# A change to a kernel

A Trainium2 kernel in Tile. Each change is traced through the code before it is run; then its result is given, and at the end why.

## The inputs

From the reference program:

~~~python
D_MODEL = 1024
BATCH = 1
SEQ = 256
DEPTH = 1
MIX_WIDTH = D_MODEL
MLA_WIDTH = MIX_WIDTH // 2
RET_WIDTH = MIX_WIDTH - MLA_WIDTH
MLA_HEADS = 4
MLA_NOPE_DIM = 128
MLA_ROPE_DIM = 64
MLA_QK_DIM = MLA_NOPE_DIM + MLA_ROPE_DIM
MLA_V_DIM = MLA_WIDTH // MLA_HEADS
MLA_Q_RANK = 256
MLA_KV_RANK = 128
Q_BLOCK = 128
RET_HEADS = 4
RET_HEAD_DIM = RET_WIDTH // RET_HEADS
RET_CHUNK = 128
MEM_TOKENS = 256
CROSS_HEADS = 4
CROSS_HEAD_DIM = D_MODEL // CROSS_HEADS
N_GROUPS = 4
EXPERTS_PER_GROUP = 8
N_EXPERTS = N_GROUPS * EXPERTS_PER_GROUP
TOP_K = 2
EXPERT_FF = 256
ROPE_BASE = 10000.0
EPS = 1e-6
NEG_INF = -1e30
IN_SPLITS = (MLA_Q_RANK, MLA_KV_RANK, MLA_ROPE_DIM, RET_WIDTH, RET_WIDTH, RET_WIDTH, RET_WIDTH)
IN_COLS = sum(IN_SPLITS)
DEPTH_2 = 2
HEAD_DIM = 64
FOX_HEADS = 8
FOX_WIDTH = FOX_HEADS * HEAD_DIM
POOL_GROUPS = 4
POOL_WINDOWS = (2, 4, 8, 16)
POOL_WIDTH = D_MODEL - FOX_WIDTH
POOL_GROUP_DIM = POOL_WIDTH // POOL_GROUPS
RWKV_HEADS = D_MODEL // HEAD_DIM
def setup_inputs(seed=0):
    out = dict(first_inputs(seed))
    for name, value in second_inputs(seed + 1).items():
        if name != "x":
            out[name + "_2"] = value
    return out
def setup_inputs(seed=0):
    import zlib
    import numpy as np
    out = dict(_drawn_inputs(seed))
    spreads = {}
    factors = {'mla_q_norm_g': 7.082,
     'mla_kv_norm_g': 8.0,
     'mla_q_qk_g': 8.0,
     'mla_k_qk_g': 8.0,
     'ret_gn_g': 13.815,
     'cross_norm_g': 8.0,
     'mem_norm_g': 4.01,
     'cross_q_qk_g': 4.271,
     'cross_k_qk_g': 4.673,
     'hy_f_bias_2': 21.808,
     'hy_q_gain_2': 118.944,
     'hy_k_gain_2': 123.4,
     'rw_k_k_2': 200.0,
     'rw_ln_b_2': 200.0,
     'moe_norm_g': 8.0,
     'router_b_group': 8.0,
     'router_b_expert': 8.0,
     'ffn_norm_2': 3.246,
     'hy_pool_scale_2': 33.063,
     'rw_w0_2': 3.654,
     'rw_w1_2': 8.0,
     'rw_w2_2': 8.0,
     'rw_a0_2': 2.776,
     'rw_a1_2': 3.354,
     'rw_a2_2': 3.321,
     'rw_k_a_2': 20.662,
     'rw_r_k_2': 2.979,
     'rw_ln_w_2': 44.842}
    for name, (base, spread) in spreads.items():
        noise = np.random.default_rng([zlib.crc32(name.encode()), seed]).standard_normal(out[name].shape)
        drawn = base * np.exp(spread * noise) if base else spread * noise
        out[name] = __import__('jax').numpy.asarray(drawn.astype(out[name].dtype))
    for name, factor in factors.items():
        out[name] = (out[name] * factor).astype(out[name].dtype)
    return out
~~~

## The kernel

This version passes the check below. Parts that the changes do not touch are left out, as marked.

~~~python
import math
from contextlib import ExitStack, contextmanager
from itertools import chain
import numpy as np
import concourse.bass as bass
import concourse.tile as tile
from concourse import mybir
F32 = mybir.dt.float32
F32R = mybir.dt.float32r
I32 = mybir.dt.int32
U32 = mybir.dt.uint32
AF = mybir.ActivationFunctionType
ALU = mybir.AluOpType
AX = mybir.AxisListType
PSUM = bass.MemoryType.PSUM
P = 128
D = 1024
T = 256
NEG = -1e30
EPS = 1e-6
NRAW = 5
# ... lines 22 to 31 stand in the diff
    f32 = np.float32
    i = np.arange(P)
    causal = np.where(i[None, :] <= i[:, None], 0.0, NEG)
    inv = [np.power(10000.0, -np.arange(n, dtype=np.float64) / n).astype(f32) for n in (32, 64)]
    c["base"] = np.concatenate([np.eye(P), causal, np.tile(np.concatenate(inv)[None, :], (P, 1))], axis=1).astype(f32)
    j, t = np.arange(P)[:, None], np.arange(T)[None, :]
    ret = []
    for h in range(4):
        lg = math.log1p(-(2.0 ** (-5 - h)))
        ret.append(np.where(t >= j, np.exp((t - j) * lg) * (128 ** -0.5), 0.0))
# ... lines 42 to 45 left out
    tt = np.arange(T)
# ... lines 47 to 87 left out
def pack(inp):
# ... lines 89 to 92 left out
    g, u, d = (np.asarray(inp[f"expert_w_{n}"])[0] for n in ("gate", "up", "down"))
    up = np.stack([a.reshape(8, 2, 2, 8, P, 256) for a in (g, u)], axis=5).transpose(0, 3, 1, 4, 2, 5, 6).reshape(8, 16, P, CW)
# ... lines 95 to 102 left out
class Feat:
    def __init__(self, b, nk, tag, bufs, pool=None):
        self.h = []
        for k in range(0, nk, 4):
            n = min(4, nk - k)
            self.h.append(
                [
                    (pool or b.pp).tile([P, n * T], F32R, tag=tag if tag == "k4" else f"{tag}{s}", bufs=bufs or 2, name=b.nm(tag)).rearrange("p (k c) -> p k c", k=n)
                    for s in range(2)
                ]
            )
    def k(self, k, lo=0, hi=T):
        return [self.h[k // 4][s][:, k % 4, lo:hi] for s in range(2)]
    def blk(self, k, n, lo=0, hi=T):
        return [self.h[k // 4][s][:, k % 4 : k % 4 + n, lo:hi] for s in range(2)]
# ... lines 118 to 120 left out
    def k(self, k, lo=0, hi=T):
        return [self.h[k // 4][:, k % 4, s, lo:hi] for s in range(2)]
# ... lines 123 to 126 left out
        self.f, self.k0 = f, k0
    def k(self, k, lo=0, hi=T):
        return self.f.k(self.k0 + k, lo, hi)
class Norm:
# ... lines 131 to 134 left out
    def half(self, c):
        b = self.b
        for i in range(2 * c, 2 * c + 2):
# ... lines 138 to 141 left out
            for k in range(2):
                f1, f2 = self.f.k(2 * i + k)
                src = ps[:, k * T : (k + 1) * T]
# ... lines 145 to 147 left out
        self.last = i_.ins, j_.ins
# ... lines 149 to 164 left out
class Block:
    def __init__(self, ctx, tc, I, C, out, dbg=None, phases="ABCDEFG"):
        self.ctx, self.tc, self.nc, self.I, self.C, self.out = ctx, tc, tc.nc, I, C, out
# ... lines 168 to 170 left out
        self.wp = e(tc.tile_pool(name="wp", bufs=1))
# ... lines 172 to 176 left out
        self.n2, self.n4, self.nf, self.nw, self.sw = 8, 4, 4, 3, 1024
# ... lines 178 to 182 left out
        if "A" in phases or "B" in phases:
            with tc.tile_pool(name="pM", bufs=1, reuse_waits="tile") as self.pm:
                if "A" in phases:
                    self.n2, self.nw, self.sw = 6, 4, 512
                    with tc.tile_pool(name="pA", bufs=1, reuse_waits="tile") as self.pp:
                        x = self.phase_a(x, "B" in phases)
                    self.dump("xA", x)
                if "B" in phases:
# ... lines 191 to 195 left out
                    with tc.tile_pool(name="pB", bufs=1, reuse_waits="tile") as self.pp:
# ... lines 197 to 199 left out
        if "C" in phases:
# ... lines 201 to 203 left out
            with tc.tile_pool(name="pC", bufs=1, reuse_waits="tile") as self.pp:
# ... lines 205 to 211 left out
        self.n2, self.nf, self.nw, self.sw = 8, 4, 3, 1024
        for l, (a, b) in enumerate(("DE", "FG")):
            self.ffn_pool = None
            if a in phases:
                with tc.tile_pool(name="p" + a, bufs=1, reuse_waits="tile") as self.pp:
# ... lines 217 to 231 left out
    def right(self, name):
        return self.tc.tile_pool(name=name, bufs=1, side="right", reuse_waits="tile")
    def nm(self, s="t"):
        self.n += 1
        return f"{s}_{self.n}"
    def t(self, shape, tag, bufs=1, dt=F32):
        pool = self.small if shape[-1] * (shape[1] if len(shape) > 2 else 1) <= 32 else self.side or self.pp
        return pool.tile(list(shape), dt, tag=tag, bufs=bufs, name=self.nm(tag))
    def s2(self, n, p=P):
        return self.pp.tile([P, 512], F32, tag="s2", bufs=self.n2, name=self.nm("s2"))[:p, :n]
    def s4(self, n, p=P):
        return self.pp.tile([P, 1024], F32, tag="s4", bufs=self.n4, name=self.nm("s4"))[:p, :n]
    def psa(self, w=512):
        return self.pa.tile([P, 512], F32, tag="acc", name=self.nm("acc"))[:, :w]
    def psb(self, w=512, p=P):
        return self.pb.tile([P, 512], F32, tag="ps", name=self.nm("ps"))[:p, :w]
# ... lines 248 to 253 left out
    def mm(self, out, lhsT, rhs, start, stop):
        return self.nc.tensor.matmul(out, lhsT, rhs, start=start, stop=stop, skip_group_check=True)
    def mm3(self, out, a, b, start, stop):
        self.mm(out, a[0], b[0], start, False)
        self.mm(out, a[0], b[1], False, False)
        self.mm(out, a[1], b[0], False, stop)
    def tr(self, out, in_):
        k = in_.shape[0]
        self.nc.tensor.transpose(out, in_, self.ident[:k, :k])
    def act(self, out, in_, func=AF.Copy, **kw):
        self.nc.scalar.activation(out, in_, func, **kw)
    def tt(self, out, a, b, op):
        self.nc.vector.tensor_tensor(out, a, b, op)
    def stt(self, out, a, s, b, op0=ALU.mult, op1=ALU.mult):
        self.nc.vector.scalar_tensor_tensor(out, a, s, b, op0, op1)
    def ts(self, out, a, s1, s2=None, op0=ALU.mult, op1=None):
# ... lines 270 to 281 left out
    def split(self, src, tag="f", bufs=2):
        shape = list(src.shape)
# ... lines 284 to 291 left out
    def split_to(self, a, b, src, sub=None):
        i = self.nc.scalar.copy(a, src)
        j = (sub or self.nc.vector).tensor_tensor(b, src, a.bitcast(F32), ALU.subtract)
        self.last_split = i.ins, j.ins
    @contextmanager
    def behind(self, *ins):
        with ExitStack() as s:
            for i in ins:
                s.enter_context(self.tc.issue_after(i))
            yield
# ... lines 302 to 305 left out
    def wchunk(self, w, k0, nk, c0, ncol):
        if (k0, nk, c0, ncol) in self.early:
            return self.early.pop((k0, nk, c0, ncol))
        r = self.wp.tile([P, CW], F32, tag="w", bufs=NRAW, name=self.nm("w"))
        r = r[:, : nk * ncol].rearrange("p (k c) -> p k c", k=nk)
        ins = self.nc.sync.dma_start(r, w[k0 * P : (k0 + nk) * P, c0 : c0 + ncol].rearrange("(k p) c -> p k c", p=P))
        if self.ahead < 18:
            with self.behind(ins.ins):
                self.load_experts(1)
        return r
    def wsplit(self, r):
        nk, ncol = r.shape[1], r.shape[2]
        step = max(1, self.sw // ncol)
        out = []
        for k0 in range(0, nk, step):
            n = min(step, nk - k0)
            w = max(self.sw, ncol)
            ab = [
                (self.sp or self.pp).tile([P, w], F32R, tag=f"w{s}", bufs=self.nw, name=self.nm("ws"))[: r.shape[0], : n * ncol].rearrange("p (k c) -> p k c", k=n)
                for s in (1, 2)
            ]
            self.split_to(*ab, r[:, k0 : k0 + n, :], self.sub)
            out += [[ab[0][:, j, :], ab[1][:, j, :]] for j in range(n)]
        return out
    def lin_tm_g(self, f, w, c0, ncol, nk, evac, ts=(0, 1)):
        ps = {t: self.psa(ncol) for t in ts}
        step = min(nk, CW // ncol)
        for k0 in range(0, nk, step):
            kk = min(step, nk - k0)
            w12 = self.held.get((k0, c0)) or self.wsplit(self.wchunk(w, k0, kk, c0, ncol))
            for k in range(kk):
                for t in ts:
                    self.mm3(
                        ps[t],
                        f.k(k0 + k, t * P, (t + 1) * P),
                        w12[k],
                        k0 + k == 0,
                        k0 + k == nk - 1,
                    )
            if k0 + step >= nk:
                for late in [evac(t, ps[t]) for t in ts]:
                    if late:
                        late()
            yield
    def lin_tm(self, *a):
        for _ in self.lin_tm_g(*a):
# ... lines 352 to 355 left out
        for _ in range(n):
# ... lines 357 to 372 left out
        at = 0
# ... lines 374 to 385 left out
    def to_fm(self, src, nk, f, t, k0=0):
# ... lines 387 to 393 left out
    def new_f(self, nk=8, tag="f", bufs=None):
        return Feat(self, nk, tag, bufs or self.nf)
# ... lines 396 to 413 left out
        ps = self.psb(T)
# ... lines 415 to 427 left out
        sq = self.s2(512).rearrange("p (h w) -> p h w", h=H)
# ... lines 429 to 442 left out
        kk = self.s2(2 * n).rearrange("p (t n) -> p t n", t=2)
        self.ts(kk, ang, 1.0 / (2 * math.pi))
        magic = 12582912.0
        self.ts(kk, kk, magic, op0=ALU.add)
        self.ts(kk, kk, magic, op0=ALU.subtract)
# ... lines 448 to 476 left out
    def softmax(self, ps, n, H, scale, diag=None):
# ... lines 478 to 488 left out
        nm = self.t([P, 8], "nmx", 4)[:, :H]
# ... lines 490 to 494 left out
        rc = self.t([P, 8], "rc", 4)[:, :H]
# ... lines 496 to 499 left out
    def phase_a(self, x, with_memory):
        nc, I = self.nc, self.I
        rows = self.vec_b(I["rowA"], 1280, "rowA")
        gq, gkv, gqq, gkk, gg = (rows[:, a:b] for a, b in ((0, 256), (256, 384), (384, 576), (576, 768), (768, 1280)))
        f, rx, _ = self.norm_fm([x[:, 0, :], x[:, 1, :]], self.col["attn_norm_g"])
# ... lines 505 to 507 left out
        W = I["w_in"][0]
# ... lines 509 to 553 left out
        mix = self.mla(cb, fc, gqq, gkk)
# ... lines 555 to 560 left out
    def lin_res(self, f, w, x, after=None, parts=((0, (0, 1), 0), (1, (0, 1), 1))):
# ... lines 562 to 572 left out
        nc, I = self.nc, self.I
        mix = self.new_f()
# ... lines 575 to 645 left out
        fq, fk = FeatView(fc, 0), FeatView(fc, 2)
# ... lines 647 to 683 left out
    def units(self, scores, turn, us, n, after=None):
# ... lines 685 to 707 left out
        ps = self.psb(512)
# ... lines 709 to 746 left out
    def memory(self):
        nc, I = self.nc, self.I
        m = self.pm.tile([P, 2, D], F32, name="mem")
        nc.gpsimd.dma_start(m, I["mem"][0].rearrange("(t p) d -> p t d", p=P))
        rows = self.pm.tile([P, 512], F32, name="rowB")
# ... lines 752 to 755 left out
        W = I["cross_w_kv"][0]
# ... lines 757 to 759 left out
            def k(_, *a):
                return box["f"].k(*a)
# ... lines 762 to 768 left out
        nc, I = self.nc, self.I
        self.fillers(*self.rest)
        self.fill(2)
        f, _, he = self.norm_fm([x[:, 0, :], x[:, 1, :]], self.col["cross_norm_g"], self.po, "o")
# ... lines 773 to 807 left out
    def cross_out(self, o, x, after=None):
# ... lines 809 to 827 left out
    def phase_c(self, x, o, with_next):
        nc, I = self.nc, self.I
# ... lines 830 to 843 left out
        pl = self.psb(72).rearrange("p (t e) -> p t e", t=2)
# ... lines 845 to 873 left out
        s2 = self.t([P, 2], "ssD")
        self.tt(s2, ss[:, :, 0], ss[:, :, 1], ALU.add)
        r = self.rstd(s2, 1.0 / D, EPS, self.small.tile([P, 2], F32, name="rC"))
        lg = self.pp.tile([P, 2, 36], F32, name="lg")
        self.tt(lg, pl, r.unsqueeze(2).broadcast_to([P, 2, 36]), ALU.mult)
        route = self.route(lg, bb, iota)
        A = next(route)
        pp = self.psb(64).rearrange("p (t e) -> p t e", t=2)
# ... lines 882 to 893 left out
        Pm, ins = slots(0)
# ... lines 895 to 904 left out
        for g in range(8):
# ... lines 906 to 972 left out
            if g < 7:
                with self.tc.issue_after(got.ins):
                    Pm, _ = slots(g + 1)
        for n in range(2):
            for t in range(2):
                sl = slice(n * 512, (n + 1) * 512)
# ... lines 979 to 985 left out
    def overflow(self, x, r, gain, over, acc, ow):
        nc = self.nc
        W = self.I["experts"].rearrange("(g n h) p c -> g n h p c", n=12, h=2)
        raw = lambda n: ow[:, :n]
# ... lines 990 to 999 left out
        with self.tc.For_i(0, 8) as g, self.tc.For_i(0, 2) as i, self.tc.For_i(0, 2) as j:
# ... lines 1001 to 1005 left out
            for b in range(2):
                pg, pu = self.psb(T), self.psb(T)
# ... lines 1008 to 1025 left out
    def route(self, lg, bb, iota):
# ... lines 1027 to 1032 left out
        def best(v, nm_):
            top, at = tl(nm_ + "m", 8), self.pp.tile([P, 8], U32, name=nm_ + "i")
# ... lines 1035 to 1059 left out
        for t in both:
            last = nc.vector.scalar_tensor_tensor(A[:, t], iota[:, :32], ei[t][:, 1:2], A[:, t], ALU.is_equal, ALU.add)
# ... lines 1062 to 1076 left out
    def lin_fm_g(self, f, w, c0, ncol, nk, evac):
        for j in range(0, ncol, 256):
            ps = self.psa(512)
            for k0 in range(0, nk, 4):
                kk = min(4, nk - k0)
                w12 = self.wsplit(self.wchunk(w, k0, kk, c0 + j, 256))
                self.fm_acc(ps, w12, f, k0, kk, nk)
                if k0 + 4 >= nk:
                    evac(j // 256, ps)
                yield
    def lin_fm(self, *a):
        for _ in self.lin_fm_g(*a):
            pass
    def fm_acc(self, ps, w12, f, k0, kk, nk):
        for k in range(kk):
            for b in range(2):
                self.mm3(
                    ps[:, b * T : (b + 1) * T],
                    [w[:, b * P : (b + 1) * P] for w in w12[k]],
                    f.k(k0 + k),
                    k0 + k == 0 and b == 0,
                    k0 + k == nk - 1,
                )
    def phase_d(self, x, with_ffn):
        nc, I = self.nc, self.I
        I = {k[:-2]: v for k, v in I.items() if k.endswith("_2")}
        side = self.right("pDs")
        self.side = side.__enter__()
        rows = self.t([P, 128], "rowD", 1)
        gq, gk = rows[:, :64], rows[:, 64:]
        band = self.t([P, 4, 384], "band", 1)
        pw = self.t([P, 4, P], "pw", 1)
        psc = self.t([P, 4], "psc", 1)
        f, rx, he = self.norm_fm([x[:, 0, :], x[:, 1, :]], self.col["mix_norm_2"][:, :8])
        W = I["hy_w_in"][0]
# ... lines 1112 to 1148 left out
        def pools():
            for g in range(0, 4, 2):
                pp = self.psb(512)
                for j in range(2):
                    us = [u[:, k, (g + j) * P : (g + j + 1) * P] for k in range(2)]
                    self.mm(pp[:, j * T : (j + 1) * T], us[0], band[:, g + j, :T], True, False)
                    self.mm(pp[:, j * T + P : (j + 1) * T], us[1], band[:, g + j, T:], False, True)
                pl = self.s2(512)
# ... lines 1157 to 1160 left out
                for j in range(2):
                    src = pm[:, j * T : (j + 1) * T]
# ... lines 1163 to 1170 left out
        def forget():
            r = self.wchunk(W, 0, 8, 2048, 8)
            w12 = [self.pp.tile([P, 1024], F32R, tag=f"w{s}", bufs=self.nw, name=self.nm("ws")).rearrange("p (k r h) -> p k r h", k=8, r=16) for s in (1, 2)]
# ... lines 1174 to 1195 left out
        def turn(p, t, h0, par):
            H = 4 // (t + 1)
            hs = slice(h0 + par, h0 + 2 * H, 2)
            for kt in range(t + 1):
# ... lines 1200 to 1202 left out
                src = pq.rearrange("p (h c) -> p h c", h=H)
# ... lines 1204 to 1207 left out
        self.fillers(
            self.lin_tm_g(f, W, 1024, 512, 8, lambda t, ps: self.act(v[:, t, :], ps, scale=rx[t])),
            self.lin_fm_g(f, W, 1536, 512, 8, sg_evac),
            self.lin_tm_g(f, W, 2056, 512, 8, lambda t, ps: self.act(u[:, t, :], ps, scale=rx[t])),
# ... lines 1212 to 1218 left out
        nc.sync.dma_start(pw, I["hy_pool_w"][0].rearrange("g c d -> c g d"))
# ... lines 1220 to 1224 left out
        self.act(sg, sg, AF.Sigmoid)
        for h0 in range(0, 8, 4):
            po = self.psb(512)
            for h in range(h0, h0 + 4):
                r = slice(h % 2 * 64, h % 2 * 64 + 64)
                c = (h - h0) // 2 * T
                self.mm(po[r, c : c + T], v[:, 0, h * 64 : (h + 1) * 64], pT[0][:, h, :], True, False)
                self.mm(po[r, c + P : c + T], v[:, 1, h * 64 : (h + 1) * 64], pT[1][:, h, :], False, True)
            b = h0 // 2
            z = self.s2(512).rearrange("p (b c) -> p b c", b=2)
            self.tt(z, po.rearrange("p (b c) -> p b c", b=2), sg[:, b : b + 2, :], ALU.mult)
            self.split_to(*o.blk(b, 2), z)
        side.__exit__(None, None, None)
        self.side = None
        return self.lin_res(o, I["hy_w_out"][0], x, self.open_ffn(x, 0) if with_ffn else None)
    def phase_f(self, x, with_ffn):
        nc = self.nc
        I = {k[3:-2]: v[0] for k, v in self.I.items() if k.startswith("rw_")}
        self.n2, self.nf, self.nw, self.sw = 7, 3, 3, 512
        side_ = self.right("pFs")
        side = side_.__enter__()
        c_ = {}
        for n in ("cum", "gmask", "sel"):
            c_[n] = side.tile(list(self.C[n].shape), F32, name="c_" + n)
        k8 = lambda slot, w=2048: (self.pp if slot in (0, 6) else side).tile([P, 2080], F32, tag=f"k8{slot}", bufs=1, name=self.nm("k8"))[:, :w]
        k4 = lambda n, tag="k4", bufs=8: side.tile([P, D], F32, tag=tag, bufs=bufs, name=self.nm(n))
        k32 = lambda n: k4(n).rearrange("p (a b) -> p a b", a=32)
        fmt = lambda slot: k8(slot).rearrange("p (i c t) -> p i c t", i=8, c=4)
        kb = lambda n, dt=F32: self.pp.tile([P, 4160], dt, tag="kb", bufs=1, name=self.nm(n))
        sg = kb("sg")[:, :2048].rearrange("p (t d) -> p t d", t=2)
        mu = self.col["rw_mu_2"]
        a0c, kkc, kac, rkc = (self.col[f"rw_{n}_2"] for n in ("a0", "k_k", "k_a", "r_k"))
        hF = k8(0).rearrange("p (k c) -> p k c", k=8)
        dF = k8(6).rearrange("p (k c) -> p k c", k=8)
        dg = self.norm_diag([x[:, 0, :], x[:, 1, :]])
        with self.behind(self.rooted):
            for n, ap in c_.items():
                nc.gpsimd.dma_start(ap, self.C[n])
        for b in range(4):
            ps = self.psb(512)
            for k in range(2):
                for t in range(2):
                    self.mm(ps[:, k * T + t * P : k * T + (t + 1) * P], x[:, t, (2 * b + k) * P : (2 * b + k + 1) * P], dg[t], True, True)
            for k in range(2):
                self.act(hF[:, 2 * b + k, :], ps[:, k * T : (k + 1) * T], AF.Copy, scale=self.col["mix_norm_2"][:, 8 + 2 * b + k : 9 + 2 * b + k])
# ... lines 1270 to 1284 stand in the diff
                xm = self.s2(512).rearrange("p (k c) -> p k c", k=2)
                for k in range(2):
                    c = i * 8 + b + k
# ... lines 1288 to 1361 stand in the diff
        em = k8(4, 2080).rearrange("p (i c j) -> p i c j", i=8, c=4)
        for t in range(2):
            for i in range(0, 8, 2):
                pc = self.psb(260)
                for b in range(2):
                    self.mm(pc[:, b * 130 : b * 130 + 130], sg[:, t, (i + b) * P : (i + b + 1) * P], c_["cum"], True, True)
                pv = pc.rearrange("p (b c j) -> p b c j", b=2, c=2)
                for d, sc in ((ep, 1.0), (em, -1.0)):
                    self.act(d[:, i : i + 2, 2 * t : 2 * t + 2, :], pv, AF.Exp, scale=sc)
        Dc = side.tile([P, 8, 3], F32, name="Dc")
        self.tt(Dc, ep[:, :, 0:3, 64], em[:, :, 1:4, 0], ALU.mult)
        def fl(ap):
            return ap.rearrange("p i c t -> p (i c) t")
        def f4(ap):
            return ap.rearrange("p i (c q) t -> p (i c) q t", q=2)
        def p4(ps):
            return ps.rearrange("p (n q t) -> p n q t", q=2, t=64)
# ... lines 1379 to 1389 stand in the diff
            cs = slice(c * 512, c * 512 + 512)
            def go(t, ps):
                for q in range(2):
                    self.act(UV[2 * t + q][Ks(q), cs], ps[Ks(q)])
            return go
        kan = side.tile([P, 8], F32, name="kan")
        self.ts(kan, kac, -1.0, 1.0, ALU.mult, ALU.add)
        KB = kb("kb")[:, :4096].rearrange("p (i c x) -> p i c x", i=8, c=4)
        pairs = KB.rearrange("p i (c q) (h t) -> p (i c) (q h) t", q=2, h=2)
        keys = lambda sl: pairs[:, 2 * sl.start : 2 * sl.stop, 0:4:3, :]
        taken = lambda sl: pairs[:, 2 * sl.start : 2 * sl.stop, 1:3, :]
        kT = lambda rh, i, c: KB[rh, i, c, Ks(c % 2)]
        bT = lambda rh, i, c: KB[rh, i, c, Us(c % 2)]
        sel = c_["sel"]
        bon = side.tile([P, 2, 16], F32, name="bon")
# ... lines 1405 to 1419 stand in the diff
                self.act(sq[:, bs], ps[:, bs], AF.Square, scale=kkc[:, i : i + 1])
            nr = self.t([P, 2, 4], "nr", 2)
            self.ts(nr, head_sums(sq, sel.unsqueeze(1).broadcast_to([P, 2, 2])), 1e-24, op0=ALU.max)
            nc.vector.reciprocal(nr, nr)
            nx = self.s2(512).rearrange("p (t h w) -> p t h w", t=2, h=4)
            self.scaled = nc.scalar.activation(nx, nr.unsqueeze(3).broadcast_to([P, 2, 4, 64]), AF.Sqrt).ins
            for b in range(2):
                i = 2 * j + b
                self.act(taken(slice(i, i + 1)), p4(ps[:, b * T : (b + 1) * T]), AF.Copy, scale=kkc[:, i : i + 1])
            for b in range(2):
                i = 2 * j + b
                self.act(am[:, b * T : (b + 1) * T], av[:, i].rearrange("p c t -> p (c t)"), AF.Identity, scale=kac[:, i : i + 1], bias=kan[:, i : i + 1])
            pn = self.psb(512)
            for b in range(2):
                for t in range(2):
                    self.tr(pn[:, b * T + t * P : b * T + (t + 1) * P], nx[:, t, 2 * b : 2 * b + 2, :].rearrange("p h w -> p (h w)"))
            kk = taken(sl)
            self.tt(kk, kk, p4(pn), ALU.mult)
            self.stt(f4(ar[:, sl, :, 0, :]), kk, -1.0, f4(ep[:, sl, :, 0:64]), ALU.mult, ALU.mult)
# ... lines 1439 to 1470 stand in the diff
        nc.gpsimd.memset(Xl.rearrange("p a b -> p (a b)")[:, 0 : 1024 : 33], 1.0)
        gm = c_["gmask"]
        halves = [slice(64 * hh, 64 * hh + 64) for hh in range(2)]
        for p in range(2):
            pl = [self.psb(512).rearrange("p (n x) -> p n x", n=8) for _ in range(2)]
            for i in range(8):
                for q in range(2):
                    for ps, rh in zip(pl, halves):
                        last = self.mm(ps[Us(q), i, :], bT(rh, i, 2 * p + q), ar[rh, i, 2 * p + q, 0, :], True, True)
            for hh in range(2):
                for q in range(2):
                    for b in range(2):
                        r = slice(Us(q).start + 32 * b, Us(q).start + 32 * b + 32)
# ... lines 1484 to 1494 stand in the diff
            G.append(k8((2, 3, 4, 0)[c]).rearrange("p (h x) -> p h x", h=16))
            nc.gpsimd.memset(G[c][Us(q), :, 0:64], 0.0)
            parts = (Ks(q), slice(0, 64)), (slice(0, P), slice(64, P))
            for i0 in (0, 4):
                pp = [self.psa(512).rearrange("p (n x) -> p n x", n=4) for _ in range(2)]
                for i in range(i0, i0 + 4):
                    for ps, rh in zip(pp, halves):
                        self.mm(ps[:, i - i0, :], KB[rh, i, c, :], ar[rh, i, c, :, :].rearrange("p x t -> p (x t)"), True, True)
                for hh, ps in enumerate(pp):
                    for r, cs_ in parts:
                        if c == 3:
                            m = gm[r, P * q + cs_.start : P * q + cs_.stop].unsqueeze(1).broadcast_to([r.stop - r.start, 4, 64])
# ... lines 1507 to 1509 left out
                yield
            for r, cs_ in parts if c != 3 else ():
                m = gm[r, P * q + cs_.start : P * q + cs_.stop].unsqueeze(1)
                nc.gpsimd.tensor_tensor(G[c][r, :, cs_], G[c][r, :, cs_], m.broadcast_to([m.shape[0], 16, 64]), ALU.mult)
        BK = [k4("BK") for c in range(3)]
        def turned(c):
            for i0 in (0, 4):
                ps = self.psa(512)
                for i in range(i0, i0 + 4):
                    self.tr(ps[:, (i - i0) * P : (i - i0 + 1) * P], KB[:, i, c, :])
                self.act(BK[c][:, i0 * P : (i0 + 4) * P], ps)
                yield
        for c in range(4):
# ... lines 1523 to 1543 stand in the diff
                    for q in range(2):
                        for ps, rh in zip(pl, halves):
                            self.mm(ps[r[q], 8 * p + i, :], ar[rh, i, 2 * p + q, 0, 32:64], bT(rh, i, 2 * p + q)[:, 0:32], True, True)
            for hh in range(2):
                for q in range(2):
                    self.act(Lo[r[q], hh::2, :], pl[hh][r[q]])
            yield
# ... lines 1551 to 1559 stand in the diff
        X = [self.pp.tile([P, D], F32R, tag="f1", bufs=self.nf, name=self.nm("X")).bitcast(F32).rearrange("p (n t) -> p n t", n=16) for _ in range(2)]
        P1 = Ll
        places = [(p, q, slice(16 * p, 16 * p + 16), *(slice(Us(q).start + s, Us(q).start + s + 32) for s in (0, 32))) for p in range(2) for q in range(2)]
        for p, q, ns, b0, b1 in places:
            nc.gpsimd.memset(X[p][b1, :, 0:32], 0.0)
        def merge(lhs, rk, rhs, copies):
            for p in range(2):
# ... lines 1567 to 1572 left out
        def to_p1(ps, p, q, ns, b0, b1):
            self.moved = nc.vector.tensor_copy(P1[b0, ns], ps[b0]).ins
        def to_x(ps, p, q, ns, b0, b1):
            self.merged = nc.vector.tensor_copy(X[p][b0, :, 32:64], ps[b0]).ins
        merge(Lo, 1, XC, to_p1)
        merge(YC, 0, P1, to_x)
        with self.behind(self.moved):
            for p, q, ns, b0, b1 in places:
                self.act(X[p][b0, :, 0:32], XC[b0, ns])
                filled = nc.scalar.copy(X[p][b1, :, 32:64], XC[b1, ns])
        held = {}
        both = kb("held", F32R)[:, :4096].rearrange("p (n s k c) -> p n s k c", n=2, s=2, k=2)
        for k0 in (0, 2):
            r = self.wchunk(I["w_o"], k0, 2, 512, 512)
            ab = both[:, k0 // 2]
            with self.behind(self.merged, filled.ins):
                self.split_to(ab[:, 0], ab[:, 1], r)
            held[k0, 512] = [[ab[:, 0, k], ab[:, 1, k]] for k in range(2)]
        gb = [[self.s2(512) for _ in range(2)] for _ in range(2)]
        pool = nc.gpsimd.tensor_tensor
        h8 = lambda ap: ap.rearrange("p (h c) -> p h c", h=8)
        for p in range(2):
            for hb in range(2):
                for q in range(2):
                    bq = bon[Ks(q), p, hb::2].unsqueeze(2).broadcast_to([64, 8, 64])
                    pool(h8(gb[p][hb][Ks(q)]), h8(UV[2 * p + q][Ks(q), hb * 512 : hb * 512 + 512]), bq, ALU.mult)
        Rp = [k4("R") for q in range(2)]
        for q in range(2):
            ins = nc.gpsimd.memset(Rp[q][Ks(q)], 0.0)
        for hb in range(2):
            sl = slice(hb * 512, (hb + 1) * 512)
            ln = [self.s2(512) for _ in range(2)]
            for n in range(2):
                nc.gpsimd.dma_start(ln[n], self.I["rowF"][n * D + hb * 512 : n * D + hb * 512 + 512].partition_broadcast(P))
            with self.tc.issue_after(ins.ins):
                for p in range(2):
                    pool(gb[p][hb], gb[p][hb], ln[1], ALU.add)
                    pool(gb[p][hb], gb[p][hb], gt[p][:, sl], ALU.mult)
                    pool(gt[p][:, sl], ln[0], gt[p][:, sl], ALU.mult)
        S = [None]
        states = k4("S").rearrange("p (n i v) -> p n i v", n=2, i=8)
        o = self.new_f()
        yss, todo = [], []
        hs_ = lambda h: slice((h % 2 * 8 + h // 2) * 64, (h % 2 * 8 + h // 2 + 1) * 64)
        cs = lambda h: slice(h // 2 * 64, h // 2 * 64 + 64)
        heads = [range(hb, 16, 2) for hb in range(2)]
        half = [slice(hb * 512, hb * 512 + 512) for hb in range(2)]
        pr, pu = [self.psb(512) for _ in range(2)], [self.psb(512) for _ in range(2)]
# ... lines 1621 to 1640 left out
        for c in range(4):
# ... lines 1642 to 1660 left out
            if c < 3:
                S.append(states[:, c % 2])
                for hb in range(2):
# ... lines 1664 to 1671 left out
                    ins = nc.vector.tensor_tensor(new, pv, Dc[r, :, c].unsqueeze(2).broadcast_to([64, 8, 64]), ALU.mult)
# ... lines 1673 to 1702 left out
        self.n2, self.n4, self.nf, self.nw, self.sw = 8, 4, 4, 3, 1024
# ... lines 1704 to 1706 left out
        pp = self.ffn_pool.__enter__()
# ... lines 1708 to 1723 left out
    def ffn(self, x, l):
        nc, I = self.nc, self.I
        self.pp, self.side, self.n2, self.nf, self.nw, self.sw = self.ffn_set
# ... lines 1727 to 1732 left out
        def down(c, h12):
            ws = []
# ... lines 1735 to 1738 left out
            steps = [(b, *a) for a in places for b in range(2)] if c == n - 1 else [(b, *a) for b in range(2) for a in places]
# ... lines 1740 to 1747 left out
        def paired(ps, w12, k0):
            for k in range(4):
                for b in range(2):
                    a1, a2 = [w[:, b * P : (b + 1) * P] for w in w12[k]]
# ... lines 1752 to 1759 left out
        for c in range(n):
            prods = []
            for w in (wg, wu):
                ps = self.psb(512) if c == 0 else [self.psb(512) for _ in range(2)]
                for k0 in (0, 4):
                    if first:
                        w12 = first.pop(0)
                    else:
                        with self.behind(*self.ffn_norm.last if c == 0 else ()):
                            w12 = self.wsplit(self.wchunk(w, k0, 4, c * 256, 256))
# ... lines 1770 to 1774 left out
            pg, pu = prods
# ... lines 1776 to 1787 left out
        for t in range(2):
            for m in range(2):
                sl = slice(m * 512, (m + 1) * 512)
                self.stt(x[:, t, sl], acc[2 * t + m], rx[t], x[:, t, sl], ALU.mult, ALU.add)
        return x
    def group_norm(self, ps, H, W, eps, engines=2, root=False):
# ... lines 1794 to 1815 left out
        for h in range(H):
            sl = slice(h * W, (h + 1) * W)
# ... lines 1818 to 1826 left out
def kernel(**inputs):
# ... lines 1828 to 1830 left out
    arrays, I, C = {}, {}, {}
    inputs = {k: np.asarray(v) for k, v in inputs.items()}
    inputs.update(pack(inputs))
    for name in _INS:
        a = np.ascontiguousarray(inputs[name])
        arrays[f"in_{name}_dram"] = a
        I[name] = nc.dram_tensor(f"in_{name}_dram", a.shape, mybir.dt.from_np(a.dtype), kind="ExternalInput").ap()
# ... lines 1838 to 1846 left out
~~~

## The check

Each version is built for the chip and then run in the instruction-level simulator with its race detector on. The run must end, and the outputs must be finite and agree with the reference within bounds. A version can fail by a data race, a semaphore race, a deadlock, NaN or inf, wrong values, a read of memory that it has not written, or a refusal by the build. The simulator fills memory that was never written with NaN and refuses most reads of bytes that still belong to an earlier tile. Tile gives a tile its slot at its first write; tiles of one tag take their slots in the order in which the code first writes them, while other ready work may be reordered; a deadlock over slots is found when the kernel is built.

## Change 1, to the kernel above

~~~diff
--- before.py
+++ after.py
@@ -22,10 +22,10 @@
 NPC = 10
 CW = 1024
 BETWEEN = dict(
-    keys=("v", "", "", "v", "", "", "", "v"),
-    removals=("v", "v", "", ""),
-    substitution="vcvvpgpggtgtppgttppt",
-    chunks=(("", "", "tt"), ("p", "p", ""), ("", "", ""), ("", "", "")),
+    keys=("", "", "", "", "", "", "", ""),
+    removals=("r", "", "", ""),
+    substitution={0: "r", 4: "r", 8: "rc", 12: "r", 16: "r", 20: "r", 24: "r", 28: "pvpvpvtptvpvvvpvttggggtt"},
+    chunks=(("", "", ""), ("p", "p", ""), ("", "", ""), ("", "", "")),
 )
 def make_consts():
     c = {}
@@ -1270,15 +1270,6 @@
             s = slice(2 * b, 2 * b + 2)
             self.tt(dF[:, s, 1:], hF[:, s, : T - 1], hF[:, s, 1:], ALU.subtract)
             self.ts(dF[:, s, 0:1], hF[:, s, 0:1], -1.0)
-        def mix_apart(i):
-            f = Feat(self, 8, "k4", 8, side)
-            for b in range(0, 8, 2):
-                xm = k4("xm", "uv", 2)[:, :512].rearrange("p (k c) -> p k c", k=2)
-                m = mu[:, i * 8 + b : i * 8 + b + 2].unsqueeze(2).broadcast_to([P, 2, T])
-                nc.gpsimd.tensor_tensor(xm, dF[:, b : b + 2, :], m, ALU.mult)
-                nc.gpsimd.tensor_tensor(xm, xm, hF[:, b : b + 2, :], ALU.add)
-                self.split_to(*f.blk(b, 2), xm, nc.gpsimd)
-            return f
         def mix(i, f=None, blocks=range(0, 8, 2)):
             f = f or self.new_f()
             for b in blocks:
@@ -1288,74 +1279,50 @@
                     self.stt(xm[:, k, :], dF[:, b + k, :], mu[:, c : c + 1], hF[:, b + k, :], ALU.mult, ALU.add)
                 self.split_to(*f.blk(b, 2), xm)
             return f
-        def rows(ap, n, extra=None):
+        def rows(ap, n, extra=None, at=0):
             r = self.wp.tile([P, CW], F32, tag="w", bufs=NRAW, name=self.nm("w"))
-            nc.sync.dma_start(r[:n], ap)
-            m = n
+            nc.sync.dma_start(r[at : at + n], ap)
             if extra is not None:
-                nc.sync.dma_start(r[n : n + 1], extra.unsqueeze(0))
-                m = n + 1
-            return self.wsplit(r[:m].rearrange("p (k c) -> p k c", k=2))
-        def small_split(n):
-            return [self.pp.tile([P, T], F32R, tag=f"lo{s}", bufs=2, name=self.nm("lo"))[:n] for s in range(2)]
-        def low_rank(f, w1):
-            ps = self.psb(T, 64)
-            w12 = self.wsplit(self.wchunk(w1, 0, 8, 0, 64))
-            for k in range(8):
-                self.mm3(ps, w12[k], f.k(k), k == 0, k == 7)
-            return ps
-        def low_split(ps, func, n):
-            u = self.s2(T, n)
-            if n > 64:
-                nc.vector.memset(u[64:n], 1.0)
-            self.act(u[:64], ps, func)
-            us = small_split(n)
-            self.split_to(us[0], us[1], u)
-            return us
-        fa = mix_apart(4)
-        fg = mix_apart(5)
+                nc.sync.dma_start(r[at + n : at + n + 1], extra.unsqueeze(0))
+            return r
+        def scaled(r, parts):
+            nk = r.shape[1]
+            m = self.s2(nk * r.shape[2]).rearrange("p (k c) -> p k c", k=nk)
+            return m, [
+                nc.vector.tensor_tensor(
+                    m[:, :, c0 : c0 + n], r[:, :, c0 : c0 + n], mu[:, i * 8 + k0 : i * 8 + k0 + nk].unsqueeze(2).broadcast_to([P, nk, n]), ALU.mult
+                )
+                for i, k0, c0, n in parts
+            ]
+        wl = self.wp.tile([P, CW], F32, tag="w", bufs=NRAW, name=self.nm("w")).rearrange("p (k c) -> p k c", k=8)
+        for n, c0 in (("w1", 0), ("a1", 64)):
+            nc.sync.dma_start(wl[:, :, c0 : c0 + 64], I[n].rearrange("(k p) c -> p k c", p=P))
+        w2 = rows(I["w2"], 64, I["w0"])
+        a2 = rows(I["a2"], 64, at=64)
+        ws = [scaled(wl[:, k0 : k0 + 4], ((1, k0, 0, 64), (4, k0, 64, 64)))[0] for k0 in (0, 4)]
+        pw = self.psb(T)
+        for k in range(8):
+            self.mm(pw, wl[:, k, :], hF[:, k, :], k == 0, False)
+        for k in range(8):
+            self.mm(pw, ws[k // 4][:, k % 4, :], dF[:, k, :], False, k == 7)
+        lo = self.pp.tile([P, T], F32, tag="lo", bufs=2, name=self.nm("lo"))
+        ua = self.pp.tile([P, T], F32, tag="lo", bufs=2, name=self.nm("lo"))
+        uw = lo[:65]
+        nc.vector.memset(lo[64:65], 1.0)
+        self.act(uw[:64], pw[:64], AF.Tanh)
+        nc.vector.tensor_copy(ua[64:], pw[64:])
+        fk = mix(2)
         ar = side.tile([P, 4096], F32, name="ar").rearrange("p (i c x t) -> p i c x t", i=8, c=4, x=2)
-        fr = mix(0)
-        fw = self.new_f()
-        pr = [self.psa(512) for _ in range(4)]
-        for k in range(8):
-            raw = self.wchunk(I["w_r"], k, 1, 0, D)
-            for j in range(4):
-                if j % 2 == 0:
-                    w = self.wsplit(raw[:, :, j * 256 : j * 256 + 512])[0]
-                self.fm_acc(pr[j], [[a[:, j % 2 * 256 : j % 2 * 256 + 256] for a in w]], fr, k, 1, 8)
-            if k in range(1, 5, 1):
-                with self.behind(*self.last_split):
-                    mix(1, fw, (2 * (k - 1) // 1,))
-        for j in range(4):
-            self.act(ar[:, 2 * j : 2 * j + 2, :, 1, :].rearrange("p i c t -> p (i c) t"), pr[j].rearrange("p (n t) -> p n t", t=64))
-        uw = low_split(low_rank(fw, I["w1"]), AF.Tanh, 65)
-        ua = low_split(low_rank(fa, I["a1"]), AF.Copy, 64)
-        pg = self.psb(512)
-        for k0 in (0, 4):
-            w12 = self.wsplit(self.wchunk(I["g1"], k0, 4, 0, 160))
-            for k in range(4):
-                for b, n in ((0, P), (1, 32)):
-                    self.mm3(pg[:n, b * T : (b + 1) * T], [w[:, b * P : b * P + n] for w in w12[k]], fg.k(k0 + k), k0 + k == 0 and b == 0, k0 + k == 7)
-        gu = []
-        for b, n in ((0, P), (1, 32)):
-            u = self.pp.tile([P, T], F32, tag="lg", bufs=2, name=self.nm("lg"))[:n]
-            self.act(u, pg[:n, b * T : (b + 1) * T], AF.Sigmoid)
-            gu.append(u)
-        ws = rows(I["w2"], 64, I["w0"])
         for t in range(2):
             for c in range(2):
                 po = self.psb(512)
-                self.mm3(po, [q[:, t * P : (t + 1) * P] for q in uw], ws[c], True, True)
+                self.mm(po, uw[:, t * P : (t + 1) * P], w2[:65, c * 512 : c * 512 + 512], True, True)
                 self.act(sg[:, t, c * 512 : c * 512 + 512], po, AF.Sigmoid)
-        fv = mix_apart(3)
-        ws = rows(I["a2"], 64)
         av = fmt(2)
         for i in range(0, 8, 2):
             po = self.psb(512)
             for b in range(2):
-                j = i + b
-                self.mm3(po[:, b * T : (b + 1) * T], [q[:, j % 4 * P : (j % 4 + 1) * P] for q in ws[j // 4]], ua, True, True)
+                self.mm(po[:, b * T : (b + 1) * T], a2[64:, (i + b) * P : (i + b + 1) * P], ua[64:], True, True)
             for b in range(2):
                 self.act(av[:, i + b].rearrange("p c t -> p (c t)"), po[:, b * T : (b + 1) * T], AF.Sigmoid, bias=a0c[:, i + b : i + b + 1])
         ep = k8(3, 2080).rearrange("p (i c j) -> p i c j", i=8, c=4)
@@ -1379,11 +1346,6 @@
         def p3(ps):
             return ps.rearrange("p (n t) -> p n t", t=64)
         arx = lambda x_, sl: ar[:, sl, :, x_, :].rearrange("p i c t -> p (i c) t")
-        for j in range(4):
-            sl = slice(2 * j, 2 * j + 2)
-            self.tt(arx(1, sl), arx(1, sl), fl(ep[:, sl, :, 1:65]), ALU.mult)
-        uv = k8(6)
-        UV = [uv[:, :D], uv[:, D:], k4("UV", "uv", 2), k4("UV", "uv", 2)]
         Ks = lambda q: slice(64 * q, 64 * q + 64)
         Us = lambda q: slice(64 - 64 * q, 128 - 64 * q)
         def v_evac(c):
@@ -1405,15 +1367,15 @@
         rks = side.tile([P, 8, 2], F32, name="rks")
         self.tt(rks, sel.unsqueeze(1).broadcast_to([P, 8, 2]), rkc.unsqueeze(2).broadcast_to([P, 8, 2]), ALU.mult)
         sums = []
-        def head_sums(src, by):
-            ps = self.psb(8).rearrange("p (t h) -> p t h", t=2)
+        def head_sums(src, by, psum=None):
+            ps = (psum or self.psb)(8).rearrange("p (t h) -> p t h", t=2)
             for t in range(2):
                 for b in range(2):
                     self.mm(ps[:, t, 2 * b : 2 * b + 2], src[:, b * T + t * P : b * T + (t + 1) * P], by[:, b], True, True)
             return ps
         def k_evac(j, ps):
             sl = slice(2 * j, 2 * j + 2)
-            sq, am, bo = self.s2(512), self.s2(512), self.s2(512)
+            sq, am = self.s2(512), self.s2(512)
             for b in range(2):
                 i = 2 * j + b
                 bs = slice(b * T, (b + 1) * T)
@@ -1439,32 +1401,65 @@
             self.tt(kk, kk, f4(be[:, sl]), ALU.mult)
             self.tt(am, am, ps, ALU.mult)
             self.tt(keys(sl), p4(am), f4(em[:, sl, :, 1:65]), ALU.mult)
+        def r_evac(j, ps):
+            sl = slice(2 * j, 2 * j + 2)
+            bo = self.s2(512)
+            self.tt(arx(1, sl), p3(ps), fl(ep[:, sl, :, 1:65]), ALU.mult)
             nc.gpsimd.tensor_tensor(p4(bo), f4(ar[:, sl, :, 1, :]), keys(sl), ALU.mult)
             sums.append((j, bo))
             if j:
                 bonus()
         def bonus():
             j, bo = sums.pop(0)
-            nc.vector.tensor_copy(bon[:, :, 4 * j : 4 * j + 4], head_sums(bo, rks[:, 2 * j : 2 * j + 2, :]))
-        fk = mix(2)
-        be = fmt(0)
+            nc.vector.tensor_copy(bon[:, :, 4 * j : 4 * j + 4], head_sums(bo, rks[:, 2 * j : 2 * j + 2, :], self.psa))
+        be = ar[:, :, :, 1, :]
         for j in range(4):
             sl = slice(2 * j, 2 * j + 2)
-            nc.gpsimd.tensor_tensor(fl(be[:, sl]), fl(av[:, sl]), fl(em[:, sl, :, 1:65]), ALU.mult)
-        def aside(steps):
-            self.sub = nc.gpsimd
-            for _ in steps:
-                self.sub = None
+            self.tt(fl(be[:, sl]), fl(av[:, sl]), fl(em[:, sl, :, 1:65]), ALU.mult)
+        fr = mix(0, Feat(self, 8, "k4", 8, side))
+        fv = [self.pp.tile([P, D], F32R, tag=f"f{s}", bufs=self.nf, name=self.nm("fv")).bitcast(F32).rearrange("p (k c) -> p k c", k=4) for s in (0, 1)]
+        for k in range(8):
+            self.stt(fv[k // 4][:, k % 4, :], dF[:, k, :], mu[:, 24 + k : 25 + k], hF[:, k, :], ALU.mult, ALU.add)
+        pg = self.psb(320).rearrange("p (t c) -> p t c", t=2)
+        for k0, nk in ((0, 6), (6, 2)):
+            r = self.wchunk(I["g1"], k0, nk, 0, 160)
+            for k1 in range(0, nk, 3):
+                n = min(3, nk - k1)
+                m, _ = scaled(r[:, k1 : k1 + n], ((5, k0 + k1, 0, 160),))
+                for k in range(n):
+                    kk = k0 + k1 + k
+                    for t in range(2):
+                        for f_, w_ in ((hF, r[:, k1 + k]), (dF, m[:, k])):
+                            self.mm(pg[:, t], f_[:, kk, t * P : (t + 1) * P], w_, kk == 0 and t == 0 and f_ is hF, kk == 7 and f_ is dF)
+        gs = self.s2(320).rearrange("p (t c) -> p t c", t=2)
+        self.act(gs, pg, AF.Sigmoid)
+        gu = [self.pp.tile([P, T], F32, tag="lg", bufs=2, name=self.nm("lg"))[:n] for n in (P, 32)]
+        for (b, n), u in zip(((0, P), (1, 32)), gu):
+            ps = self.psb(T, n)
+            for t in range(2):
+                self.tr(ps[:, t * P : (t + 1) * P], gs[:, t, b * P : b * P + n])
+            nc.vector.tensor_copy(u, ps)
+        def values():
+            for c in range(2):
+                ps = [self.psa(512) for _ in range(2)]
+                for k0 in range(0, 8, 2):
+                    w = self.wchunk(I["w_v"], k0, 2, c * 512, 512)
+                    for k in (k0, k0 + 1):
+                        for t in range(2):
+                            self.mm(ps[t], fv[k // 4][:, k % 4, t * P : (t + 1) * P], w[:, k - k0], k == 0, k == 7)
+                    if k0 < 6:
+                        yield
+                for t in range(2):
+                    v_evac(c)(t, ps[t])
                 yield
-                self.sub = nc.gpsimd
-            self.sub = None
-        steps = {"v": chain.from_iterable(aside(self.lin_tm_g(fv, I["w_v"], c * 512, 512, 8, v_evac(c))) for c in range(2))}
+        steps = {"v": values(), "r": self.lin_fm_g(fr, I["w_r"], 0, D, 8, r_evac)}
+        uv = k8(6)
+        UV = [uv[:, :D], uv[:, D:], k4("UV", "uv", 2), k4("UV", "uv", 2)]
         def run(spec):
             for k in spec:
                 next(steps[k], None)
         for s, _ in zip(BETWEEN["keys"], self.lin_fm_g(fk, I["w_k"], 0, D, 8, k_evac)):
             run(s)
-        bonus()
         Lc, Lo, Ll, Xl = (k32(n) for n in ("Lc", "Lo", "Ll", "Xl"))
         XC = Lc
         nc.gpsimd.memset(Xl, 0.0)
@@ -1484,11 +1479,9 @@
                         self.act(Lc[r, 16 * p + hh : 16 * p + 16 : 2, :], pl[hh][r, :, 32 * b : 32 * b + 32])
                 run(BETWEEN["removals"][2 * p + hh])
         nc.vector.transpose(Ll, Lc.rearrange("p n t -> p t n"))
-        for s in range(31):
-            n, m = 31 - s, s + 1
-            pr = self.s2(n * m).rearrange("p (a b) -> p a b", a=n)
-            self.tt(pr, Ll[:, m:, s : s + 1].broadcast_to([P, n, m]), Xl[:, s : s + 1, 0:m].broadcast_to([P, n, m]), ALU.mult)
-            self.tt(Xl[:, m:, 0:m], Xl[:, m:, 0:m], pr, ALU.add)
+        Lp = [self.psb(512).rearrange("p (t s) -> p t s", t=32) for _ in range(2)]
+        for h in range(2):
+            nc.scalar.copy(Lp[h], Ll[:, :, 16 * h : 16 * h + 16])
         G = []
         def products(c):
             q = c % 2
@@ -1523,21 +1516,17 @@
             nc.gpsimd.memset(UV[c][Us(c % 2)], 0.0)
         gt = []
         def gate():
-            gs_ = []
-            for b, n in ((0, P), (1, 32)):
-                gs_.append(small_split(n))
-                self.split_to(*gs_[b], gu[b])
-            gss = [rows(I["g2"][b * P : b * P + n, :], n) for b, n in ((0, P), (1, 32))]
+            g2 = [rows(I["g2"][b * P : b * P + n, :], n) for b, n in ((0, P), (1, 32))]
             gt.extend(self.wp.tile([P, CW], F32, tag="w", bufs=NRAW, name=self.nm("gt")) for _ in range(2))
             for c in range(2):
                 for t in range(2):
                     po = self.psa(512)
-                    for b in range(2):
-                        self.mm3(po, [q[:, t * P : (t + 1) * P] for q in gs_[b]], gss[b][c], b == 0, b == 1)
+                    for b, n in ((0, P), (1, 32)):
+                        self.mm(po, gu[b][:, t * P : (t + 1) * P], g2[b][:n, c * 512 : c * 512 + 512], b == 0, b == 1)
                     self.act(gt[t][:, c * 512 : c * 512 + 512], po)
                     yield
         def corners():
-            pl = [self.psb(512).rearrange("p (n s) -> p n s", n=16) for _ in range(2)]
+            pl = [self.psa(512).rearrange("p (n s) -> p n s", n=16) for _ in range(2)]
             r = [slice(Us(q).start + 32, Us(q).start + 64) for q in range(2)]
             for p in range(2):
                 for i in range(8):
@@ -1551,9 +1540,16 @@
         steps["c"] = corners()
         steps["p"] = chain.from_iterable(products(c) for c in range(4))
         steps["t"] = chain.from_iterable(turned(c) for c in range(3))
-        steps["g"] = aside(gate())
-        with self.behind(last.ins, self.scaled):
-            run(BETWEEN["substitution"])
+        steps["g"] = gate()
+        pr2 = self.psb(512)
+        for s in range(31):
+            n, m = 31 - s, s + 1
+            at = s % 2 * 256
+            pr = pr2[:, at : at + n * m].rearrange("p (a b) -> p a b", a=n)
+            self.tt(pr, Lp[s // 16][:, m:, s % 16 : s % 16 + 1].broadcast_to([P, n, m]), Xl[:, s : s + 1, 0:m].broadcast_to([P, n, m]), ALU.mult)
+            self.tt(Xl[:, m:, 0:m], Xl[:, m:, 0:m], pr, ALU.add)
+            with self.behind(last.ins, self.scaled):
+                run(BETWEEN["substitution"].get(s, ""))
         YC = k8(0)[:, :D].rearrange("p (a b) -> p a b", a=32)
         nc.vector.transpose(XC.rearrange("p n t -> p t n"), Xl)
         inverse = nc.vector.transpose(YC.rearrange("p n s -> p s n"), Xl.rearrange("p t s -> p s t"))
~~~

### Trace

1. Hunks in order.
- `BETWEEN`: the `v` steps leave `keys` and `removals`. New `r` steps: one in `removals`, and at s = 0, 4, …, 24. At s = 28 a string of `p`, `v`, `t`, `g`.
- `mix_apart` is removed, with its GpSimd work and its `k4` and `uv` tiles.
- Low-rank paths become plain fp32 matmuls: `wl`, `w2`, `a2` (tag `w`, 5 bufs), `ws` (`s2`), `pw` (`psb`), `lo`, `ua` (tag `lo`). `fk` moves up.
- The scaling of `arx(1, …)` and the `uv`/`UV` allocation leave this place.
- `head_sums` takes a pool argument, and `bo` leaves `k_evac`.
- New `r_evac`; `be` aliases `ar[:, :, :, 1, :]`; `fr` in `k4`; `fv` in `f0`/`f1`; `pg`, `gs`, `gu`, `values()`. The `bonus()` after the keys loop is deleted.
- The substitution loop is removed here, and `Lp` (two `psb`) is copied from `Ll`.
- `gate` is unsplit, and `corners` moves to `psa`.
- The substitution loop returns with `pr2` in PSUM and `run` inside it.

2. Do the low-rank products equal the old ones? `mix` computes `dF * mu + hF`, so the product is `W.T @ hF + (mu * W).T @ dF`. `scaled` uses `mu` block 1 for columns 0:64 (`w1`, formerly `mix(1)`) and block 4 for columns 64:128 (`a1`, formerly `mix_apart(4)`). `ws` is [128, 4, 128] = 512 columns. `pw` has `start` only at `k == 0` of the first loop, in its own bank. `uw` rows 0:64 come from the Tanh and row 64 from the memset. `w2[:65]` is written by two DMAs. `a2[64:]` and `ua[64:]` are both written on partitions 64:128 and both start at 64, so the tile row position matches. Every read has its writer.

3. Does the shared bank `pg` accumulate correctly? The order is k, t, then (`hF`, `dF`). Only `kk == 0 and t == 0 and f_ is hF` sets `start`. The Trainium skill, PSUM — Partial Sum Buffer, states that the first-matmul flag clears the written-bits of the whole bank on the quadrants written, and that later groups on disjoint columns overwrite where the bit is clear. Here t = 0 owns columns 0:160 and t = 1 owns 160:320, all on 128 partitions, which meets that condition. Chunks are 6 × 160 = 960 ≤ 1024 columns, `m` is at most 480 columns, and `kk` runs 0..7 with `mu` block 5. The transpose of `gs[:, t, 128:160]` fills `ps[:32]`, matching `gu[1]`.

4. Is `be` overwritten before use? `k_evac` reads it in `self.tt(kk, kk, f4(be[:, sl]), ALU.mult)`. All four `k_evac` calls are traced in the keys loop, whose specs are now empty. `r_evac` writes `arx(1, sl)` later, a write-after-read on the tile `ar` that Tile orders. `products` reads `ar[rh, i, c, :, :]` from s = 28 on, after the last `r` at s = 24.

5. Are the generators run to their last evacuation? `r`: `lin_fm_g` over 1024 columns yields 4 × 2 = 8 times, with `evac` before each second yield. The calls are 1 in `removals` plus 7 at s = 0..24, which makes 8. In `pvpvpvtptvpvvvpvttggggtt` there are 8 `v` (2 × 4 yields), 6 `t` (3 × 2), 4 `g` and 6 `p`; `chunks` adds 2 `p` for 8. All counts match.

6. Do the slots suffice?
- `k4`, 8 bufs: `fr` takes 4 and `Lc, Lo, Ll, Xl` take 4. `BK` is first written at s = 28, after the last reader of `fr`.
- `f0`/`f1`, `nf` = 3: `fk` takes two each and `fv` one each.
- `k8(6)`: `uv` waits for the readers of `dF` (`pw`, `fk`, `fr`, `fv`, `pg`), and none of them needs `UV`.
- `w`, 5 bufs: three live at the start, four in `gate`.
- PSUM pool sizes are in lines left out. The old code held four `psa` (`pr`) and holds four `psb` (`pr, pu`) at once. The new peak is `Lp` 2 + `pr2` 1 in `psb`, and `values` 2 + `products` 2 in `psa`.

No tag exceeds those counts.

7. Is the PSUM substitution legal and in range? `n * m` is 31 at s = 0 (columns 0:31), 256 at s = 15 (columns 256:512, the peak) and 31 at s = 30. `Lp[1][:, 31:, 14:15]` at s = 30 is `Ll` column 30. The same PSUM page allows VectorE one tensor input from PSUM and requires 4-byte writes. The first `tt` reads `Lp` from PSUM and `Xl` from SBUF, the second reads `pr` from PSUM and `Xl` from SBUF, and all writes are fp32. Both operations satisfy the rule.

8. Who writes `bon`? `bon = side.tile([P, 2, 16], F32, name="bon")` is written only in `bonus`: `tensor_copy(bon[:, :, 4 * j : 4 * j + 4], …)`, with j popped from the front of `sums`. Running `r_evac`:
- j = 0: append 0, no call; `sums` = [0].
- j = 1: append 1, pop 0; writes columns 0:4.
- j = 2: append 2, pop 1; writes columns 4:8.
- j = 3: append 3, pop 2; writes columns 8:12; `sums` = [3].

The fourth pop was the `bonus()` after the keys loop, which the diff deletes. Could the call sit elsewhere? No added line calls it outside `r_evac`, and `steps` has no key for it. The last hunk ends at `inverse = …`, and the lines from there to the first read of `bon` are printed, apart from the body of `merge`. An unchanged call in a left-out part is excluded by the old counts: four appends, three pops in `k_evac` and one after the loop leave `sums` empty, so a further pop would have raised. Columns 12:16 of `bon` therefore have no writer.

9. Are those columns read? `bq = bon[Ks(q), p, hb::2]` takes columns 0, 2, …, 14 for hb = 0 and 1, 3, …, 15 for hb = 1. The first `pool(h8(gb[0][0][Ks(0)]), …, bq, ALU.mult)` already reads columns 12 and 14 on partitions 0:64. `bon` lives in `pFs`, a right-side pool, and `pDs` used the right side earlier. The exact address cannot be formed from the printed lines. If those bytes belong to an earlier tile, the simulator refuses the read at this instruction. If they were never written, they hold NaN.

10. Weighing. Steps 2 to 7 found no refusal, slot cycle or race ahead of this point, though the pool sizes are unseen. The missing write of step 8 is certain on every schedule, and it is met at the first GpSimd multiply that reads `bq`. Phase F runs late, after several pools have occupied SBUF, so the bytes most likely belong to an earlier tile. The forecast is a failure on the read of unwritten `bon[:, :, 12:16]`.

Verdict before the run: it reads memory that it has not written, or goes out of bounds (chance of passing: 3 in 100).

### Result

The version read memory that it had not written, or went out of bounds.

~~~text
RuntimeError: Attempt to read data for sbuf tensor bon_7078 (id: 1402) accessed memory that's potentially conflicting with
  - ws_1615_6823 (line 324, 
~~~

## Trying a fix

Steps 8 and 9 found this fault. The message names `bon_7078`, whose columns 12:16 have no writer, and `ws_1615_6823`, a `wsplit` tile whose bytes it took over; the message is cut at line 324. The fourth `bonus()` must follow the last append to `sums` and precede `bq`.

~~~diff
--- before.py
+++ after.py
@@ -1551,4 +1551,5 @@
             with self.behind(last.ins, self.scaled):
                 run(BETWEEN["substitution"].get(s, ""))
+        bonus()
         YC = k8(0)[:, :D].rearrange("p (a b) -> p a b", a=32)
         nc.vector.transpose(XC.rearrange("p n t -> p t n"), Xl)
~~~

After the substitution loop `sums` holds only j = 3, so one `bonus()` writes columns 12:16 before `gb` reads them. The generators for `r`, `v`, `t`, `g` and `c` have ended and `p` stands between evacuated pairs, so one `psa` tile is available. The last `bo` keeps one of seven `s2` slots a little longer. The main remaining risk is a second fault, such as a numerical bound, that the refused read hid. Chance of passing: 86 in 100.

The patched version passed the check.

The pass confirms that a fourth pop after the loop, before `bq`, is enough in the simulator; the patched version was not run on a chip. It cures the fault and undoes nothing of the change. One detail of the forecast needs correcting: `r`, `v`, `t`, `g` and `c` had not "ended" but each stood at its last yield. Two others rest on left-out lines: that `p` had evacuated its banks, and that the `psa` pool is large enough. No other printed place shows the slip.

## Why change 1 failed

The deciding rule comes from the check: the simulator refuses most reads of bytes that still belong to an earlier tile. Before the change, the `bonus()` after the keys loop drained the last entry of `sums`, so every column of `bon` was written before `bq` read it.

A chip would be harmed too (not run): by the code, stale bytes would be multiplied into `gb`.

The trace in hindsight. Step 8 decided it, by running `sums` for j = 0..3, and step 9 found the reader. Step 6 rested on PSUM pool sizes in left-out lines, and step 8 ruled out an unseen `bonus()` by the old counts; the results agree with both. The message settles the doubt of step 9: the bytes belonged to an earlier tile, and the read was refused. The patched version adds only one `bonus()` call and passes in the simulator, so the slots and the shared bank `pg` raised nothing there.

To carry over. When a deferred step that lags its producer by one trip is moved to another callback, count the appends against the pops and find the call that drains the last entry before the first read of the output tile.
